# A change to a kernel

A Trainium2 kernel in Tile. Each change is traced through the code before it is run; then its result is given, and at the end why.

## The inputs

From the reference program:

~~~python
D_MODEL = 1024
BATCH = 1
SEQ = 256
DEPTH = 2
DEC_BATCH = 1
DEC_SEQ = 1024
PAST_LEN = 128
N_MIXERS = 2
N_GLA = (DEPTH + 1) // 2
N_SG = DEPTH // 2
GLA_HEADS = 4
GLA_DK = D_MODEL // 2
GLA_DV = D_MODEL
GLA_HK = GLA_DK // GLA_HEADS
GLA_HV = GLA_DV // GLA_HEADS
GLA_RANK = 16
GLA_TAU = 16.0
GLA_CHUNK = 64
SG_CHUNK = 128
SG_GROUPS = 4
SG_WIDTH = D_MODEL
SG_GD = SG_WIDTH // SG_GROUPS
FFN_HIDDEN = -(-8 * D_MODEL // 768) * 256
EPS = 1e-6
kernel_name = 'hybrid_gla_sgu_adaln_encoder'
_first_inputs = setup_inputs
_narrow_inputs = setup_inputs
~~~

The reference program's inputs, by name, type and shape:

~~~text
x_prompt: float32 [1, 256, 1024]
x_sample: float32 [1, 1024, 1024]
c_prompt: float32 [1, 1024]
c_sample: float32 [1, 1024]
norm_g: float32 [2, 4, 1024]
w_ada: float32 [2, 1024, 6144]
b_ada: float32 [2, 6144]
gla_w_in: float32 [1, 1024, 3072]
gla_w_gk1: float32 [1, 2, 1024, 16]
gla_w_gk2: float32 [1, 2, 16, 512]
gla_b_gk: float32 [1, 2, 512]
gla_g_head: float32 [1, 256]
gla_w_out: float32 [1, 1024, 1024]
sg_w_in: float32 [1, 1024, 2048]
sg_b_in: float32 [1, 2048]
sg_ln_g: float32 [1, 1024]
sg_ln_b: float32 [1, 1024]
sg_w_s: float32 [1, 4, 128, 128]
sg_b_s: float32 [1, 4, 128]
sg_w_out: float32 [1, 1024, 1024]
ffn_w_in: float32 [2, 1024, 5632]
ffn_w_out: float32 [2, 2816, 1024]
~~~

## The kernel

This version passes the check below. Parts that the changes do not touch are left out, as marked.

~~~python
from contextlib import ExitStack
import concourse.bass as bass
import concourse.tile as tile
from concourse import mybir
from concourse._compat import with_exitstack
from concourse.masks import make_identity
F32 = mybir.dt.float32
F32R = mybir.dt.float32r
U32 = mybir.dt.uint32
AF = mybir.ActivationFunctionType
ALU = mybir.AluOpType
PSUM = bass.MemoryType.PSUM
DRAM = bass.MemoryType.DRAM
D = 1024
KD = 8
NP = 256
NS = 1024
HID = 2816
NH = HID // 128
HEADS = 4
EPS = 1e-6
GELU_A = 0.7978845608028654
GELU_B = 0.044715 * GELU_A
BLK = {"A": 512, "B": 512, "C": 256}
COND = {"A": 0, "B": 0, "C": 1}
ORDER = ["C", "A", "B"]
DRING = 5
# ... lines 28 to 33 stand in the diff
    tc: tile.TileContext,
    x_prompt, x_sample, c_prompt, c_sample, norm_g, w_ada, b_ada,
    gla_w_in, gla_w_gk1, gla_w_gk2, gla_b_gk, gla_g_head, gla_w_out,
    sg_w_in, sg_b_in, sg_ln_g, sg_ln_b, sg_w_s, sg_b_s, sg_w_out,
    ffn_w_in, ffn_w_out, y_prompt, y_sample,
):
    nc = tc.nc
    pe, act, dve, pool, dma = nc.tensor, nc.scalar, nc.vector, nc.gpsimd, nc.sync.dma_start
    const = ctx.enter_context(tc.tile_pool(name="const", bufs=1))
    hp = ctx.enter_context(tc.tile_pool(name="hp", bufs=1))
    rawp = ctx.enter_context(tc.tile_pool(name="rawp", bufs=3))
    up = ctx.enter_context(tc.tile_pool(name="up", bufs=DRING))
    psp = ctx.enter_context(tc.tile_pool(name="psp", bufs=1, space=PSUM))
    drp = ctx.enter_context(tc.tile_pool(name="drp", bufs=1, space=DRAM))
    uid = [0]
    def nm(s):
        uid[0] += 1
        return f"{s}_{uid[0]}"
    def ps_mm(wide=True):
        ps_mm.i += 1
        if wide and ps_mm.i % 5 >= 2:
            return ps_so()
        return psp.tile([128, 512], F32, tag="mm", bufs=2, name=nm("pmm"))
    ps_mm.i = 0
    def ps_ax():
        return psp.tile([128, 512], F32, tag="ax", bufs=3, name=nm("pax"))
    def ps_so():
        return psp.tile([128, 512], F32, tag="so", bufs=3, name=nm("pso"))
# ... lines 62 to 64 left out
    pool.memset(ones_d, 1.0 / D)
# ... lines 66 to 68 left out
    vec2 = const.tile([128, 96], F32)
    mods = [const.tile([128, 6, 2, 8], F32, name=nm("mods")) for _ in range(2)]
    sct = const.tile([128, 2, 8], F32)
    V_NG, V_GK, V_SGB, V_GH, V_C = 0, 64, 72, 80, 82
    hhi = {b: hp.tile([128, KD, n], F32R, name=nm("hhi" + b)) for b, n in BLK.items()}
    hlo = {b: hp.tile([128, KD, n], F32R, name=nm("hlo" + b)) for b, n in BLK.items()}
# ... lines 75 to 81 stand in the diff
            self.ready = []
            self.pos = 0
            self.n = 0
            self.spare = None
            self.pair = None
        def raw(self, src, shape):
            raw = rawp.tile([128, 1024], F32, tag="raw", name=nm("raw"))
            if shape is None:
                dma(out=raw, in_=src)
            else:
# ... lines 92 to 98 stand in the diff
                hi, lo = both[:, 0, :], both[:, 1, :]
# ... lines 100 to 111 stand in the diff
            elif key[0] == "us":
                w = self.sums()
# ... lines 114 to 132 stand in the diff
        def next(self, key, ahead=2):
            self.ahead(1)
            k, hi, lo = self.ready.pop(0)
            assert k == key, (k, key)
            self.ahead(ahead)
            return hi, lo
    units = Units()
    class Work:
        def __init__(self):
            self.q = []
            self.credit = 0.0
        def push(self, gen):
            self.q.append(gen)
            return gen
        def tick(self, us):
            self.credit += us
            while self.q and self.credit > 0:
                try:
                    self.credit -= next(self.q[0])
                except StopIteration:
                    self.q.pop(0)
            if not self.q:
                self.credit = 0.0
        def drain(self, gen=None):
            while self.q and (gen is None or gen in self.q):
                g = self.q.pop(0)
                for _ in g:
                    pass
                if g is gen:
                    break
            self.credit = 0.0
    vec = Work()
    fill = Work()
    def drain_with(gen, other):
        while gen in vec.q:
            vec.tick(1.0)
            if other is not None:
                next(other, None)
    def tick(us, rate=0.7):
        vec.tick(us * rate)
        fill.tick(us)
    def cols(w, m, width=128, k0=0, kn=KD):
        v = w.rearrange("(k p) m -> p k m", p=128)
        return v[:, k0 : k0 + kn, m : m + width]
    def spec_cols(key, w, c0):
        units.specs.append((key, cols(w, c0), 128))
    def spec_half(key, w, c0, i):
        units.specs.append((key, cols(w, c0, 256, 4 * i, 4), 256))
# ... lines 181 to 183 left out
        spec_cols(("k", h), W_in, 512 + h * 128)
        for i in range(2):
            spec_half(("v", h, i), W_in, 1024 + h * 256, i)
        for i in range(2):
            spec_cols(("r", h, i), W_in, 2048 + h * 256 + i * 128)
    def spec_out(tag, w):
# ... lines 190 to 196 stand in the diff
            spec_cols(("a", L, j), wi, j * 128)
            spec_cols(("b", L, j), wi, HID + j * 128)
        for j in range(NPL, NH):
# ... lines 200 to 211 stand in the diff
    for hf in range(2):
        for i in range(4):
            units.specs.append((("sv", hf, i), cols(sg_w_in[0], 1024 + hf * 512, 512, 2 * i, 2), 512))
    for m in range(1, 8):
        spec_cols(("su", m), sg_w_in[0], m * 128)
    spec_out("so", sg_w_out[0])
    spec_ffn(1)
    def mm3(ps, w, blk, ks=range(KD)):
        hi, lo = w
        for k in ks:
            c = slice(k * 128, (k + 1) * 128)
            pe.matmul(ps, lhsT=hi[:, c], rhs=hhi[blk][:, k, :], start=(k == 0), stop=False)
            pe.matmul(ps, lhsT=hi[:, c], rhs=hlo[blk][:, k, :], start=False, stop=False)
            pe.matmul(ps, lhsT=lo[:, c], rhs=hhi[blk][:, k, :], start=False, stop=(k == KD - 1))
    def mm3_tok(ps, w2, blk, t0):
        i = 0
        for k in range(KD):
            whi, wlo = w2[k // 4]
            c = slice((k % 4) * 256, (k % 4 + 1) * 256)
            t = slice(t0, t0 + 128)
            for l, r in (
                (hhi[blk][:, k, t], whi[:, c]),
                (hlo[blk][:, k, t], whi[:, c]),
                (hhi[blk][:, k, t], wlo[:, c]),
            ):
                pe.matmul(ps, lhsT=l, rhs=r, start=(i == 0), stop=(i == 3 * KD - 1))
                i += 1
    def ada_group(L, g, wp, tag, nb, ahead=0, half=None):
        ps = ps_ax()
        pieces = [(k, hf) for k in range(KD) for hf in ((0,) if half is not None else (0, 1))]
        raws = []
        def load(i):
            k, hf = pieces[i]
            raw = wp.tile([128, 1024], F32, tag=tag, bufs=nb, name=nm("wada"))
            w = w_ada[L, k * 128 : (k + 1) * 128, g * 2048 : (g + 1) * 2048]
# ... lines 247 to 251 left out
        for i, (k, hf) in enumerate(pieces):
# ... lines 253 to 255 left out
            raw = raws[i]
# ... lines 257 to 299 left out
    def sq_add(acc, a, k, p):
        n = a.shape[-1]
        if k == 0:
            act.activation(acc, a, AF.Square)
        else:
            sq = p.tile([128, n], F32, tag="sq", name=nm("sq"))
            act.activation(sq, a, AF.Square)
            dve.tensor_add(acc, acc, sq)
    def rstd_of(acc, n, p, ones=ones_d, exp=False):
# ... lines 309 to 327 left out
    def apply_norm(blk, L, first, xt, r, keep=None, ks=range(KD)):
# ... lines 329 to 331 left out
        last = None
        for k in ks:
# ... lines 334 to 341 left out
            last = (k, u, sh)
# ... lines 343 to 348 left out
    def post_norm(blk, L, first, y, acc, xs, xd, p, acc2=None, pre=None):
# ... lines 350 to 352 left out
        kn = 512 // n
# ... lines 354 to 359 left out
        for k in range(KD):
            if k % kn == 0:
                xk = pre.pop(0)
# ... lines 363 to 376 left out
    def load_piece(p, src, blk, i):
        n = BLK[blk]
        kn = 512 // n
        t = p.tile([128, kn, n], F32, tag="xk", bufs=3, name=nm("xk"))
        dma(out=t, in_=src[blk][:, i * kn : (i + 1) * kn, :])
        return t
    def split_h(blk, k, a):
        act.copy(hhi[blk][:, k, :], a)
        dve.tensor_sub(hlo[blk][:, k, :], a, hhi[blk][:, k, :].bitcast(F32))
    def old_heads(blk, ld, hs=range(6)):
        kn = 512 // BLK[blk]
# ... lines 388 to 397 left out
    gl1 = tc.tile_pool(name="gl1", bufs=1, reuse_waits="tile")
# ... lines 399 to 403 left out
    def vproj(blk, wv, rate=1.0):
        nt = BLK[blk] // 128
        v = (g1p if blk != "B" else glp[0]).tile([128, nt, 256], F32, tag="v" + blk, name=nm("v"))
# ... lines 407 to 413 left out
    with tc.tile_pool(name="st", bufs=1, reuse_waits="tile") as st:
# ... lines 415 to 417 left out
        dma(out=rows1[V_C : V_C + 8, :], in_=c_sample.rearrange("a (k p) -> (a k) p", p=128))
        dma(out=rows1[V_C + 8 : V_C + 16, :], in_=c_prompt.rearrange("a (k p) -> (a k) p", p=128))
        dma(out=rows1[V_NG : V_NG + 64, :], in_=ngr)
        dma(out=rows1[V_GK : V_GK + 8, :], in_=gla_b_gk[0].rearrange("e (h p) -> (e h) p", p=128))
        dma(out=rows1[V_SGB : V_SGB + 8, :], in_=sg_b_in[0, 0:1024].rearrange("(k p) -> k p", p=128))
        dma(out=rows1[V_GH : V_GH + 2, :], in_=gla_g_head[0].rearrange("(k p) -> k p", p=128))
        dma(out=rows2, in_=b_ada.rearrange("l (k p) -> (l k) p", p=128))
# ... lines 425 to 432 left out
        src = {"A": (x_sample[0], 0), "B": (x_sample[0], 512), "C": (x_prompt[0], 0)}
# ... lines 434 to 436 left out
        def load_x(blk, tiles=None, bank=ps_mm):
# ... lines 438 to 443 left out
                a = rawp.tile([128, D], F32, tag="raw", name=nm("xtok"))
# ... lines 445 to 450 left out
                    (act.copy if hf or blk == "B" else dve.tensor_copy)(
                        t[:, 4 * hf : 4 * hf + 4, i * 128 : (i + 1) * 128], ps.rearrange("p (j t) -> p j t", j=4)
                    )
        class STP:
            def tile(self, shape, dt, tag, name):
                return st.tile(shape, dt, tag=tag, bufs=3 if tag == "r" else 2, name=name)
        stp = STP()
        accs = {}
        def norm_b():
            n = BLK["B"]
            acc = st.tile([128, n], F32, tag="accB", bufs=1, name=nm("acc"))
# ... lines 462 to 468 left out
        def squares(blk):
            accs[blk] = st.tile([128, BLK[blk]], F32, tag="acc" + blk, bufs=1, name=nm("acc"))
            for k in range(KD):
                sq_add(accs[blk], xt[blk][:, k, :], k, stp)
        class ADP:
            i = 0
            def tile(self, shape, dt, tag, bufs, name):
                self.i += 1
                return up.tile(shape, dt, tag=("uhi", "ulo")[self.i % 2], name=name)
# ... lines 478 to 485 left out
        raw = rawp.tile([128, 1024], F32, tag="raw", name=nm("raw"))
# ... lines 487 to 505 left out
        def gk1(ps, blk, ks=range(KD)):
# ... lines 507 to 511 left out
            tmp = stp.tile([128, BLK[blk]], F32, tag="sq", name=nm("g1t"))
# ... lines 513 to 522 left out
        def qk(blk, wq, wk, rate=0.7):
# ... lines 524 to 532 left out
        def products(i, blk, n=0):
# ... lines 534 to 569 left out
        vec.drain(gen_b)
        ps = ps_mm(False)
# ... lines 572 to 575 left out
    with tc.tile_pool(name="gl", bufs=1, reuse_waits="tile") as gl:
        glp[0] = gl
        NTQ = 6
# ... lines 579 to 589 left out
        raw = rawp.tile([128, 1024], F32, tag="raw", name=nm("raw"))
# ... lines 591 to 594 left out
        for e in range(2):
            hi, lo = w2[e]
# ... lines 597 to 601 left out
        def tq(n):
            return gl.tile([128, n], F32, tag="tq", bufs=NTQ, name=nm("tq"))
        def prep(h, e, blk, out):
# ... lines 605 to 613 left out
            t1, t2 = tq(n), tq(n)
# ... lines 615 to 623 left out
            if e == 0:
                dve.tensor_tensor_scan(t1, rm, t2, 0.0, ALU.mult, ALU.add)
                last = v1[:, :, 63:64]
            else:
                dve.tensor_tensor_scan(t1[:, ::-1], rm, t2[:, ::-1], 0.0, ALU.mult, ALU.add)
                last = v1[:, :, 0:1]
# ... lines 630 to 643 left out
            t3 = lambda a: a.rearrange("p (t c) -> p t c", c=128)
# ... lines 645 to 652 left out
            j0, j1 = (128, 0) if e == 0 else (0, 1)
# ... lines 654 to 661 left out
        def step(h, e, blk, pr):
# ... lines 663 to 667 left out
            tiles = list(range(nt)) if e == 0 else list(range(nt))[::-1]
# ... lines 669 to 682 left out
            for i in range(nt):
                for j in range(2):
                    c0 = i * 128 + j * 64
# ... lines 686 to 699 left out
            for j, i in enumerate(tiles):
                S = state[e]
                c0 = i * 128
                first = seq_first and j == 0
                last = seq_last and j == nt - 1
# ... lines 705 to 733 left out
            def tile(self, shape, dt, tag, name):
                return tq(shape[1])
        tqp = TQP()
        r_done = set()
        def rproj(h, pairs):
            ws = {}
            for d, blk in pairs:
# ... lines 741 to 744 left out
                hi, lo = ws[d]
# ... lines 746 to 756 left out
        def head_norm(blk):
# ... lines 758 to 760 left out
            acc = tq(n)
# ... lines 762 to 791 left out
        def old_load(blk):
            kn = 512 // BLK[blk]
# ... lines 794 to 799 left out
        RATES = (
# ... lines 801 to 803 left out
        for h in range(HEADS):
            if h > 0:
# ... lines 806 to 808 left out
                vec.drain()
# ... lines 810 to 819 left out
            vec.drain()
            fill.drain()
            pairs = [(d, b) for b in ORDER for d in range(2)] if h == 3 else [(d, b) for d in range(2) for b in ORDER]
            fill.push(rproj(h, pairs))
            for i, (e, blk) in enumerate(STEPS):
# ... lines 825 to 827 left out
                rate = RATES[h == 3][e][blk]
# ... lines 829 to 850 left out
            fill.drain()
# ... lines 852 to 856 left out
        vec.drain()
    gl1.__exit__(None, None, None)
    yp = ctx.enter_context(tc.tile_pool(name="yp", bufs=1, reuse_waits="tile"))
    bt = ctx.enter_context(tc.tile_pool(name="bt", bufs=2, reuse_waits="tile"))
    vec.push(old_heads("B", lambda k: load_piece(bt, og_dr[0], "B", k)))
    class Halves:
        def __init__(self, tiles, per):
            self.tiles, self.per = tiles, per
# ... lines 865 to 867 left out
    def ypart(blk, h, dt=F32, shape=None):
        return yp.tile(shape or [128, 4 if blk != "C" else KD, BLK[blk]], dt, tag=f"y{blk}{h}", name=nm("y"))
    def ytile(blk):
        hs = (0, 1) if blk != "C" else (0,)
        return Halves([ypart(blk, h) for h in hs], KD // len(hs))
    def acc_tile(blk):
        return bt.tile([128, BLK[blk]], F32, tag="acc" + blk, bufs=1, name=nm("acc"))
    y_of = {}
    def out_proj(tag, L, xs, xd):
        gens = {}
        for p, blks in enumerate((["C", "A"], ["B"])):
            ys = {b: ytile(b) for b in blks}
            acc = {b: acc_tile(b) for b in blks}
            if p == 0:
                order = [(m, "C") for m in range(4)] + [(m, "A") for m in range(4)]
# ... lines 883 to 886 left out
            for m, b in order:
                if m not in w:
                    w[m] = units.next((tag, p, m), 1 if p == 0 and m < 4 else 2)
                ps = ps_mm()[:, : BLK[b]]
                mm3(ps, w[m], b)
                act.copy(ys[b][:, m, :], ps)
                sq_add(acc[b], ys[b][:, m, :], m, bt)
                tick(5.2 * BLK[b] / 512, 1.0 if p else 0.9)
            if p == 0:
                vec.drain()
                fill.drain()
                units.ahead(2)
            y_of.update(ys)
            for b in blks:
                gens[b] = boundary(b, L, True, ys[b], acc[b], xs, xd)
                if p == 0:
                    vec.push(gens[b])
        return gens
    def boundary(blk, L, first, y, acc, xs, xd):
        if xd is None:
            yield from post_norm(blk, L, first, y, acc, xs, xd, bt)
            return
        acc2 = acc_tile(blk)
        yield from post_norm(blk, L, first, y, acc, xs, xd, bt, acc2)
        yield 1.5
# ... lines 912 to 920 stand in the diff
            dve.tensor_sub(lo, t[:, i, :], hi.bitcast(F32))
        def combos(ya, yb):
            a0, a1, b0, b1 = ya.tiles + yb.tiles
            sh = [col(md, 3, 0, 4 + i) for i in range(4)]
            dsh = bt.tile([128, 4], F32, tag="dsh", bufs=1, name=nm("dsh"))
            dve.tensor_sub(dsh, md[:, 3, 0, 4:8], md[:, 3, 0, 0:4])
            for i in range(4):
                dve.tensor_sub(b0[:, i, :], a0[:, i, :], b0[:, i, :])
                yield 0.7
                dve.scalar_tensor_tensor(out=a0[:, i, :], in0=a1[:, i, :], scalar=dsh[:, i : i + 1], in1=a0[:, i, :], op0=ALU.add, op1=ALU.subtract)
                yield 0.7
                dve.scalar_tensor_tensor(out=a1[:, i, :], in0=a1[:, i, :], scalar=sh[i], in1=b0[:, i, :], op0=ALU.add, op1=ALU.subtract)
                yield 0.7
                dve.scalar_tensor_tensor(out=b1[:, i, :], in0=b1[:, i, :], scalar=sh[i], in1=a1[:, i, :], op0=ALU.add, op1=ALU.subtract)
                yield 0.7
            for i in range(4):
                split_t(b0, hhi["A"][:, i, :], hlo["A"][:, i, :], i)
                yield 0.7
            T[2] = ypart("B", 0, F32R), ypart("C", 0, F32R, [128, 4, 512])
            T[3] = tuple(fp.tile([128, 4, 512], F32R, tag=f"t3{p}", name=nm("t3")) for p in "hl")
            for n, t in ((2, a1), (3, a0)):
# ... lines 942 to 951 stand in the diff
            hi, lo = w
            xh, xl = x
            for k in range(4):
                c = slice((4 * half + k) * 128, (4 * half + k + 1) * 128)
# ... lines 956 to 974 stand in the diff
            ada = None
            if L == 0 and blk == "B":
                ada = ada_group(1, 0, rawp, "raw", 3, 2)
            drain_with(gens_in[blk], ada)
            if ada is not None:
                fill.push(ada)
            if blk == "A":
                vec.push(gens_in["B"])
            if blk == "B":
                tp = vec.push(combos(*(y_of[b] for b in "AB")))
            for j in range(NPL):
# ... lines 986 to 998 stand in the diff
            a, c = ps_so(), ps_ax()
            t1 = bt.tile([128, 512], F32, tag="t", name=nm("c11"))
            u2 = bt.tile([128, 512], F32, tag="r", name=nm("u2"))
            seven(a, wa, 0, x_part("B", 0), True)
            act.copy(t1, a)
            tick(2.7, 0.7)
            seven(c, wa, 1, x_part("B", 1), True)
            dve.tensor_add(t1, t1, c)
            act.activation(t1, t1, AF.Silu)
            tick(2.7, 0.7)
            units.ahead(2)
            pc = ps_ax()[:, :256]
            mm3(pc, wa, "C")
            sc = bt.tile([128, 256], F32, tag="xk", bufs=3, name=nm("sc"))
            act.activation(sc, pc, AF.Silu)
            tick(2.9, 0.7)
            seven(a, ws, 1, T[2], False)
            act.copy(u2, a)
            tick(2.7, 0.7)
            b = psp.tile([128, 512], F32, tag="mm", bufs=2, name=nm("pmm"))
            seven(b, ws, 0, x_part("A", 0), True)
            c22 = bt.tile([128, 512], F32, tag="sq", name=nm("c22"))
            act.copy(c22, b)
# ... lines 1022 to 1116 stand in the diff
            dma(out=t, in_=src_row.partition_broadcast(128))
            return t
        bv = bc_row(sg_b_in[0, 1024:2048], 1024)
        lng = bc_row(sg_ln_g[0], 1024)
        bsb = sg.tile([128, 4, 128], F32)
        dma(out=bsb.rearrange("p g t -> p (g t)"), in_=sg_b_s[0].rearrange("g t -> (g t)").partition_broadcast(128))
# ... lines 1123 to 1125 left out
        def gelu2(x, out):
            w = x.shape[-1]
            t = bt.tile([128, w], F32, tag="sq", name=nm("ge"))
# ... lines 1129 to 1134 left out
        def sv_proj(hf, blk, wv, rate=0.8):
            nt = BLK[blk] // 128
            if blk not in vv:
                parts = ytile(blk).tiles
                vv[blk] = Halves([t.rearrange("p k n -> p (k n)").rearrange("p (t d) -> p t d", d=1024) for t in parts], 2)
            v = vv[blk]
            c = slice(hf * 512, (hf + 1) * 512)
            for i in range(nt):
                ps = ps_mm()
                t = slice(i * 128, (i + 1) * 128)
                for k in range(KD):
                    whi, wlo = wv[k // 2]
                    w = slice((k % 2) * 512, (k % 2 + 1) * 512)
                    pe.matmul(ps, lhsT=hhi[blk][:, k, t], rhs=whi[:, w], start=(k == 0), stop=False)
                    pe.matmul(ps, lhsT=hlo[blk][:, k, t], rhs=whi[:, w], start=False, stop=False)
                    pe.matmul(ps, lhsT=hhi[blk][:, k, t], rhs=wlo[:, w], start=False, stop=(k == KD - 1))
# ... lines 1151 to 1179 left out
        def ln_apply(blk, half, lnb):
            v = vv[blk]
            mv, rs = mvs[blk]
            c = slice(half * 512, (half + 1) * 512)
# ... lines 1184 to 1187 left out
        us = {}
        def u_pre(m, blk, w):
            n = BLK[blk]
            ps = ps_mm()[:, :n]
# ... lines 1192 to 1194 left out
            us[m, blk] = u
        def u_gelu(m):
            for blk in ORDER:
                gelu2(us[m, blk], us[m, blk])
                yield 1.3 * BLK[blk] / 512
        raw = rawp.tile([128, 1024], F32, tag="raw", name=nm("raw"))
        dma(out=raw[:, 0:512].rearrange("p (g s) -> p g s", g=4), in_=sg_w_s[0].rearrange("g t s -> t g s"))
        pw = ps_ax()
        for g in range(4):
            pe.transpose(pw[:, g * 128 : (g + 1) * 128], raw[:, g * 128 : (g + 1) * 128], ident)
        dve.tensor_copy(wst.rearrange("p g t -> p (g t)"), pw)
        w_u0 = units.next(("su", 0), 2)
        w0 = [units.next(("sv", 0, i), (2, 1, 1, 0)[i]) for i in range(4)]
        for blk in ORDER:
            ada = ada_group(1, 1, rawp, "raw", 3, 2) if blk == "B" else None
            drain_with(nxt[blk], ada)
# ... lines 1211 to 1218 stand in the diff
                units.ahead(1)
            sv_proj(0, blk, w0)
        for blk in ORDER:
            vec.push(gelu_v(blk, 0))
        vec.push(u_gelu(0))
        w1 = [units.next(("sv", 1, i), (2, 1, 1, 0)[i]) for i in range(4)]
        for ib, blk in enumerate(ORDER):
            sv_proj(1, blk, w1)
            vec.push(gelu_v(blk, 1))
            vec.push(ln_stats(blk))
        lnb = bc_row(sg_ln_b[0], 1024)
        for half in range(2):
            for blk in ORDER:
                vec.push(ln_apply(blk, half, lnb))
        def u_proj(m, blk, w):
            u_pre(m, blk, w)
            u = us[m, blk]
            gelu2(u, u)
            tick(5.2 * BLK[blk] / 512, 0.7)
        def spatial(m, blk, spill=True):
# ... lines 1239 to 1241 left out
            ps = ps_ax()[:, :n]
            for i in range(nt):
                pe.matmul(ps[:, i * 128 : (i + 1) * 128], lhsT=vv[blk][:, i, m * 128 : (m + 1) * 128], rhs=wst[:, g, :], start=True, stop=True)
            t = bt.tile([128, n], F32, tag="t", name=nm("sp"))
# ... lines 1246 to 1249 left out
            u = us[m, blk]
            dve.scalar_tensor_tensor(out=u, in0=u, scalar=0.5, in1=t, op0=ALU.mult, op1=ALU.mult)
            if spill:
                dma(out=og_dr[1][blk][:, m, :], in_=u)
        def reload(blk):
            n = BLK[blk]
            kn = 512 // n
            pre = [load_piece(bt, og_dr[1], blk, 0)]
            yield 0.3
            for i in range(6 // kn):
# ... lines 1260 to 1262 left out
                for j in range(kn):
                    split_h(blk, i * kn + j, a[:, j, :])
                    yield 0.6 * n / 512
        def tail(blk):
            for m in (6, 7):
                spatial(m, blk, spill=False)
                split_h(blk, m, us[m, blk])
                yield 2.0 * BLK[blk] / 512
        for m in range(1, 6):
            w = units.next(("su", m))
            if m == 1:
                for blk in ORDER:
                    u_pre(1, blk, w)
                    tick(5.2 * BLK[blk] / 512, 1.0)
                while len(vec.q) > 3:
                    vec.drain(vec.q[0])
                vec.q.insert(0, u_gelu(1))
            else:
                for blk in ORDER:
                    u_proj(m, blk, w)
            if m == 2:
                vec.drain(vec.q[0]) if len(vec.q) > 3 else None
            if m == 5:
                vec.drain()
            for blk in ORDER:
                spatial(m - 1, blk)
        for blk in ORDER:
            spatial(5, blk)
        w67 = [units.next(("su", m)) for m in (6, 7)]
        for blk in ORDER:
            for m in (6, 7):
                u_proj(m, blk, w67[m - 6])
            vec.push(reload(blk))
            vec.push(tail(blk))
        vec.drain()
# ... lines 1298 to 1304 stand in the diff
            for j in range(4):
                pe.transpose(ps[:, j * 128 : (j + 1) * 128], y[:, hf * 4 + j, i * 128 : (i + 1) * 128], ident)
            act.copy(ot[:, hf * 512 : (hf + 1) * 512], ps)
        def rows_out(blk, y):
            d, o = dst[blk]
            for i in range(BLK[blk] // 128):
                ot = rawp.tile([128, D], F32, tag="raw", name=nm("ot"))
                for hf in range(2):
                    emit(blk, y, i, ot, hf)
                    yield 0.7
                dma(out=d[o + i * 128 : o + (i + 1) * 128, :], in_=ot)
        def rows_c():
            ts = []
            for hf in range(2):
                t = rawp.tile([128, 4, 256], F32, tag="raw", name=nm("xc"))
# ... lines 1320 to 1326 stand in the diff
                    for j in range(4):
                        pe.transpose(ps[:, j * 128 : (j + 1) * 128], ts[hf][:, j, i * 128 : (i + 1) * 128], ident)
                    act.copy(ots[i][:, hf * 512 : (hf + 1) * 512], ps)
                    yield 0.6
            fin["ots"] = ots
        def rows_y(y, tiles, ks):
            for k in ks:
                for i, ps in enumerate(tiles):
                    pe.transpose(ps[:, (k % 4) * 128 : (k % 4 + 1) * 128], y[:, k, i * 128 : (i + 1) * 128], ident)
        def ffn1_each(blk, m, y):
            if blk != "C":
                return
            act.activation(y[:, m, :], y[:, m, :], AF.Copy, scale=col(mods[1], 5, 1, m))
            if m == 6:
                vec.drain(fin["rows_c"])
                fin["t0"] = [ps_ax() for _ in range(2)]
                rows_y(y, fin["t0"], range(4))
        def finish_c(y, acc):
            d, o = dst["C"]
            ots = fin["ots"]
            t1 = [ps_mm() for _ in range(2)]
            rows_y(y, t1, range(4, 7))
            ms = ps_ax()[:, 0:2]
            for i in range(2):
                pe.matmul(ms[:, i : i + 1], lhsT=acc[:, i * 128 : (i + 1) * 128], rhs=ones_d[:, 0:1], start=True, stop=True)
            rows_y(y, t1, [7])
            r = newton(ms, 2, fp)
            for hf, ts in enumerate((fin["t0"], t1)):
                for i, ps in enumerate(ts):
                    c = slice(hf * 512, (hf + 1) * 512)
                    dve.scalar_tensor_tensor(out=ots[i][:, c], in0=ps, scalar=r[:, i : i + 1], in1=ots[i][:, c], op0=ALU.mult, op1=ALU.add)
                    dma(out=d[o + i * 128 : o + (i + 1) * 128, c], in_=ots[i][:, c])
        fin = {}
        def ffn1_done(blk, y, acc):
            fin[blk] = y
            if blk == "C":
                vec.drain()
                finish_c(y, acc)
                return
            vec.push(post_norm(blk, 1, False, y, acc, x_dr[3], None, bt))
# ... lines 1367 to 1374 stand in the diff
    "x_prompt", "x_sample", "c_prompt", "c_sample", "norm_g", "w_ada", "b_ada",
    "gla_w_in", "gla_w_gk1", "gla_w_gk2", "gla_b_gk", "gla_g_head", "gla_w_out",
    "sg_w_in", "sg_b_in", "sg_ln_g", "sg_ln_b", "sg_w_s", "sg_b_s", "sg_w_out",
    "ffn_w_in", "ffn_w_out",
]
_OUTS = [((1, 256, 1024), "float32"), ((1, 1024, 1024), "float32")]
def kernel(**inputs):
# ... lines 1382 to 1388 left out
    for name in _INS:
        a = _np.ascontiguousarray(inputs[name])
        arrays[f"in_{name}_dram"] = a
        args.append(nc.dram_tensor(f"in_{name}_dram", a.shape, _mybir.dt.from_np(a.dtype), kind="ExternalInput").ap())
    for i, (shape, dtype) in enumerate(_OUTS):
        dt = _mybir.dt.from_np(_np.dtype(dtype))
        args.append(nc.dram_tensor(f"out_{i}_dram", shape, dt, kind="ExternalOutput").ap())
# ... lines 1396 to 1399 left out
~~~

## The check

Each version is built for the chip and then run in the instruction-level simulator with its race detector on. The run must end, and the outputs must be finite and agree with the reference within bounds. A version can fail by a data race, a semaphore race, a deadlock, NaN or inf, wrong values, a read of memory that it has not written, or a refusal by the build. The simulator fills memory that was never written with NaN and refuses most reads of bytes that still belong to an earlier tile. Tile gives a tile its slot at its first write; tiles of one tag take their slots in the order in which the code first writes them, while other ready work may be reordered; a deadlock over slots is found when the kernel is built.

## Change 1, to the kernel above

~~~diff
--- before.py
+++ after.py
@@ -28,6 +28,8 @@
 END_RATE = 1.05
 VR = 1.2
 NPL = 2
+NK = NH // 2
+RUNS = "1674253"
 @with_exitstack
 def encoder_kernel(
     ctx: ExitStack,
@@ -75,7 +77,9 @@
     x_dr = [{b: drp.tile([128, KD, n], F32, name=nm("xdr" + b)) for b, n in BLK.items()} for _ in range(4)]
     r_dr = [{b: drp.tile([128, 2, n], F32, name=nm("rdr" + b)) for b, n in BLK.items()} for _ in range(2)]
     og_dr = [{b: drp.tile([128, KD, n], F32, name=nm("ogdr" + b)) for b, n in BLK.items()} for _ in range(2)]
-    g_dr = [{b: drp.tile([128, NH, n], F32, name=nm("gdr" + b)) for b, n in BLK.items()} for _ in range(2)]
+    g_dr = [drp.tile([128, NH, 256], F32, name=nm("gdr")) for _ in range(2)]
+    t_dr = [{o: drp.tile([128, NK, 512], F32, name=nm("tdr" + o)) for o in RUNS} for _ in range(2)]
+    s_dr = [drp.tile([128, NK, 4, 512], F32, name=nm("sdr")) for _ in range(2)]
     class Units:
         def __init__(self):
             self.specs = []
@@ -92,7 +96,7 @@
                 a, b = src.shape[1], src.shape[2]
                 dma(out=raw[:, : a * b].rearrange("p (a b) -> p a b", b=b), in_=src)
             return raw
-        def parts(self, raw, pair=False):
+        def parts(self, raw, pair=False, n=1024):
             self.n += pair
             if pair and self.n % 6 == 0:
                 both = self.spare()
@@ -100,12 +104,13 @@
             else:
                 hi = up.tile([128, 1024], F32R, tag="uhi", name=nm("uhi"))
                 lo = up.tile([128, 1024], F32R, tag="ulo", name=nm("ulo"))
-            act.copy(hi, raw)
-            dve.tensor_sub(lo, raw, hi.bitcast(F32))
+            act.copy(hi[:, :n], raw[:, :n])
+            dve.tensor_sub(lo[:, :n], raw[:, :n], hi[:, :n].bitcast(F32))
             return hi, lo
         def load(self):
             key, src, shape = self.specs[self.pos]
             self.pos += 1
+            n = 1024
             if key[0] == "ua":
                 self.pair = [self.raw(x, 128) for x in src]
                 w = self.pair[0]
@@ -114,19 +119,22 @@
             elif key[0] == "ub":
                 w = self.pair[1]
             elif key[0] == "ut":
-                w = self.sum[:, 2:4, :].rearrange("p s c -> p (s c)")
+                w = self.pair[0]
             else:
                 w = self.raw(src, shape)
-            self.ready.append((key, *self.parts(w, key[0][0] == "u")))
+                if shape is not None:
+                    n = src.shape[1] * src.shape[2]
+            self.ready.append((key, *self.parts(w, key[0][0] == "u", n)))
         def sums(self):
             a, b = self.pair
-            s = self.sum = self.sum_tile()
+            s = self.sum_tile()
             a1, a2, b1, b2 = a[:, 0:512], a[:, 512:1024], b[:, 0:512], b[:, 512:1024]
-            dve.tensor_add(s[:, 0, :], b1, b2)
-            dve.tensor_sub(s[:, 1, :], s[:, 0, :], a1)
-            dve.tensor_sub(s[:, 2, :], a1, b1)
-            dve.tensor_sub(s[:, 3, :], a2, s[:, 1, :])
-            return s[:, 0:2, :].rearrange("p s c -> p (s c)")
+            s1, s2 = s[:, 0, :], s[:, 1, :]
+            dve.tensor_add(s1, b1, b2)
+            dve.tensor_sub(s2, s1, a1)
+            dve.tensor_sub(a1, a1, b1)
+            dve.tensor_sub(a2, a2, s2)
+            return s.rearrange("p s c -> p (s c)")
         def ahead(self, n):
             while len(self.ready) < n and self.pos < len(self.specs):
                 self.load()
@@ -190,7 +198,12 @@
         for p in range(2):
             for m in range(8):
                 spec_cols((tag, p, m), w, m * 128)
-    CHUNKS = [(0, 2)] + [(j, 4) for j in range(2, NH, 4)]
+    CEND = 4
+    def part_w(L, o, k, n):
+        if o in "124":
+            w = ffn_w_out[L].rearrange("(k t p) (h c) -> t h p k c", t=2, p=128, h=2)
+            return w[0 if o == "1" else 1, 1 if o == "4" else 0][:, k : k + n, :]
+        return s_dr[L][:, k : k + n, "6735".index(o), :]
     def spec_ffn(L):
         wi, wo = ffn_w_in[L], ffn_w_out[L]
         for j in range(NPL):
@@ -200,12 +213,20 @@
             pair = (cols(wi, j * 128), cols(wi, HID + j * 128))
             for u in ("ua", "us", "ub", "ut"):
                 units.specs.append(((u, L, j), pair, None))
-        for j0, kn in CHUNKS[:-1]:
-            w = 1024 // kn
-            for m0 in range(0, 1024, w):
-                units.specs.append((("o", L, j0, m0), cols(wo, m0, w, j0, kn), w))
-        for j in range(CHUNKS[-1][0], NH):
-            units.specs.append((("o", L, j), wo[j * 128 : (j + 1) * 128, :], None))
+        def runs(ops):
+            for o in ops:
+                for k in range(0, NK, 2):
+                    units.specs.append((("p", L, o, k), part_w(L, o, k, min(2, NK - k)), 512))
+        def rows():
+            for j in range(NH):
+                units.specs.append((("o", L, j), wo[j * 128 : (j + 1) * 128, :], None))
+        if L == 0:
+            runs(RUNS[:5])
+            rows()
+            runs(RUNS[5:])
+        else:
+            runs(RUNS)
+            rows()
     spec_out("go", gla_w_out[0])
     spec_ffn(0)
     spec_cols(("su", 0), sg_w_in[0], 0)
@@ -912,9 +933,9 @@
         r = rstd_of(acc2, BLK[blk], bt)
         yield 2.3 * BLK[blk] / 512
         yield from apply_norm(blk, L if first else L + 1, not first, y, r)
-    def ffn_in(L, gens_in, fp):
+    def ffn_in(L, gens_in, fp, t_in):
         md = mods[L]
-        gd = g_dr[L]
+        td = t_dr[L]
         T = {}
         def split_t(t, hi, lo, i):
             act.copy(hi, t[:, i, :])
@@ -942,10 +963,42 @@
                 for i in range(4):
                     split_t(t, T[n][0][:, i, :], T[n][1][:, i, :], i)
                     yield 0.7
+        def combo4(yb):
             T[4] = ypart("A", 1, F32R), fp.tile([128, 4, 512], F32R, tag="t4l", name=nm("t4"))
             for i in range(4):
-                split_t(b1, T[4][0][:, i, :], T[4][1][:, i, :], i)
+                split_t(yb.tiles[1], T[4][0][:, i, :], T[4][1][:, i, :], i)
                 yield 0.7
+        def rights(k, a, b, c, d):
+            for o, t in (("1", a), ("2", c), ("3", d)):
+                dma(out=td[o][:, k, :], in_=t)
+            x = bt.tile([128, 512], F32, tag="r", name=nm("x"))
+            dve.tensor_sub(x, b, a)
+            dma(out=td["5"][:, k, :], in_=x)
+            yield 1.4
+            dve.tensor_sub(b, d, b)
+            dma(out=td["7"][:, k, :], in_=b)
+            yield 1.4
+            dve.tensor_add(a, b, a)
+            dma(out=td["6"][:, k, :], in_=a)
+            yield 1.4
+            dve.tensor_sub(c, a, c)
+            dma(out=td["4"][:, k, :], in_=c)
+            yield 1.4
+        def lefts():
+            w = ffn_w_out[L].rearrange("(k t p) (h c) -> k p t h c", t=2, p=128, h=2)
+            for k in range(NK):
+                for c0 in (0, 256):
+                    t = both[:, 2:4, :].rearrange("p i (u c) -> p (i u) c", u=2)
+                    for i in range(2):
+                        dma(out=t[:, 2 * i : 2 * i + 2, :], in_=w[k][:, i, :, c0 : c0 + 256])
+                    yield 5.0
+                    dve.tensor_add(t[:, 3, :], t[:, 1, :], t[:, 3, :])
+                    dve.tensor_sub(t[:, 1, :], t[:, 0, :], t[:, 1, :])
+                    yield 1.0
+                    dve.tensor_sub(t[:, 0, :], t[:, 3, :], t[:, 0, :])
+                    dve.tensor_sub(t[:, 2, :], t[:, 2, :], t[:, 0, :])
+                    dma(out=s_dr[L][:, k, :, c0 : c0 + 256], in_=t)
+                    yield 3.0
         def x_part(blk, h):
             return tuple(t[blk][:, 4 * h : 4 * h + 4, :] for t in (hhi, hlo))
         def seven(ps, w, half, x, start):
@@ -956,19 +1009,21 @@
                 for l, r in ((hi, xh), (hi, xl), (lo, xh)):
                     pe.matmul(ps, lhsT=l[:, c], rhs=r[:, k, :], start=start, stop=(k == 3 and l is lo), skip_group_check=True)
                     start = False
-        def store(blk, j, s):
-            dma(out=gd[blk][:, j, :], in_=s)
-        def plain(blk, j, w, part, s=None):
+        def store_c(j, s):
+            dma(out=g_dr[L][:, j, :], in_=s)
+        def plain(blk, j, w, part, s):
             n = BLK[blk]
-            ps = (ps_mm() if s is None or blk != "C" else ps_ax())[:, :n]
+            ps = (ps_mm() if part == 0 or blk != "C" else ps_ax())[:, :n]
             mm3(ps, w, blk)
             if part == 0:
-                s = bt.tile([128, n], F32, tag="sq", name=nm("s"))
                 act.activation(s, ps, AF.Silu)
             else:
                 dve.tensor_mul(s, s, ps)
-                store(blk, j, s)
-            return s
+                if blk == "C":
+                    store_c(j, s)
+        first = fp.tile([128, 4, 512], F32, tag="t4l", name=nm("g0"))
+        first_c = fp.tile([128, NPL, 256], F32, tag="t3h", name=nm("gc"))
+        place = {"A": first[:, 0:2, :], "B": first[:, 2:4, :], "C": first_c}
         ua, ub = [], []
         for ib, blk in enumerate(ORDER):
             us_ = 5.4 * BLK[blk] / 512
@@ -986,13 +1041,19 @@
                 if ib == 0:
                     ua.append(units.next(("a", L, j), 2))
                     ub.append(units.next(("b", L, j), 1))
-                s = plain(blk, j, ua[j], 0)
+                s = place[blk][:, j, :]
+                plain(blk, j, ua[j], 0, s)
                 tick(us_, 0.8)
                 plain(blk, j, ub[j], 1, s)
                 tick(us_, 0.8)
         vec.drain(tp)
+        vec.push(rights(0, *(first[:, i, :] for i in (0, 2, 1, 3))))
+        vec.push(combo4(y_of["B"]))
+        vec.drain()
         units.spare = lambda: ypart("B", 1, F32R, [128, 2, 1024])
-        units.sum_tile = lambda: ypart("A", 0)
+        both = ypart("A", 0)
+        units.sum_tile = lambda: both[:, 0:2, :]
+        fill.push(lefts())
         for j in range(NPL, NH):
             last = j == NH - 1
             wa, ws, wb, wt = [units.next((u, L, j), 0) for u in ("ua", "us", "ub", "ut")]
@@ -1022,95 +1083,174 @@
             tick(2.7, 0.7)
             if not last:
                 units.ahead(3)
+            else:
+                t_in(2, 2)
+            vec.drain()
             seven(a, wt, 0, T[3], False)
             dve.tensor_add(c22, c22, a)
             tick(2.7, 0.7)
             pc = ps_ax()[:, :256]
             mm3(pc, wb, "C")
             dve.tensor_mul(sc, sc, pc)
-            store("C", j, sc)
+            store_c(j, sc)
             tick(2.9, 0.7)
-            if last:
-                gl = vec.push(g_load(L, 0))
-            else:
+            if not last:
                 units.ahead(4)
             seven(a, wb, 1, T[4], False)
-            dve.tensor_mul(t1, t1, a)
-            store("B", j, t1)
+            gb = t1 if j % 2 else bt.tile([128, 512], F32, tag="accB", bufs=1, name=nm("gb"))
+            dve.tensor_mul(gb, t1, a)
             tick(2.7, 0.7)
             seven(b, wt, 1, x_part("A", 1), False)
             t2 = bt.tile([128, 512], F32, tag="xk", bufs=3, name=nm("c12"))
             dve.tensor_add(t2, u2, b)
             act.activation(t2, t2, AF.Silu)
-            dve.tensor_mul(t2, t2, c22)
-            store("A", j, t2)
+            ga = t2 if j % 2 else bt.tile([128, 512], F32, tag="accA", bufs=1, name=nm("ga"))
+            dve.tensor_mul(ga, t2, c22)
+            if j % 2:
+                vec.push(rights(j // 2, *even, ga, gb))
+            else:
+                even = ga, gb
             tick(2.7, 0.7)
+        vec.drain()
+        fill.drain()
         units.ahead(2)
-    def g_load(L, c):
-        j0, kn = CHUNKS[c]
-        for blk in ("B", "A", "C"):
-            n = BLK[blk]
-            per = 512 // n
-            for i in range(0, kn, per):
-                t = bt.tile([128, per, n], F32, tag="xk", bufs=3, name=nm("gk"))
-                dma(out=t, in_=g_dr[L][blk][:, j0 + i : j0 + i + per, :])
-                yield 0.1
-                for q in range(per):
-                    split_h(blk, (j0 + i + q) % 8, t[:, q, :])
-                    yield 0.7 * n / 512
-    def ffn_out(L, done, each=None):
-        ys, acc = {b: ytile(b) for b in BLK}, {}
-        def product(ws, blk, m, c, at):
-            j0, kn = CHUNKS[c]
-            n = BLK[blk]
-            ps = ps_mm()[:, :n]
-            for i in range(kn):
-                hi, lo, cs = at(i)
-                k = (j0 + i) % 8
-                pe.matmul(ps, lhsT=hi[:, cs], rhs=hhi[blk][:, k, :], start=(i == 0), stop=False)
-                pe.matmul(ps, lhsT=hi[:, cs], rhs=hlo[blk][:, k, :], start=False, stop=False)
-                pe.matmul(ps, lhsT=lo[:, cs], rhs=hhi[blk][:, k, :], start=False, stop=(i == kn - 1))
-            yk = ys[blk][:, m, :]
-            if c == 0:
-                act.copy(yk, ps)
+    class Rights:
+        def __init__(self, L):
+            self.L, self.got, self.n, self.pool = L, [], 0, None
+        def upto(self, loads, splits):
+            last = NK * len(RUNS)
+            while self.n + len(self.got) < min(loads, last):
+                i = self.n + len(self.got)
+                t = (bt if self.pool is None else self.pool).tile(
+                    [128, 512], F32, tag="xk" if self.pool is None else "tl", bufs=3 if self.pool is None else 4, name=nm("tl"))
+                dma(out=t, in_=t_dr[self.L][RUNS[i // NK]][:, i % NK, :])
+                self.got.append(t)
+            while self.n < min(splits, last):
+                t = self.got.pop(0)
+                hi, lo = self.place(self.n)
+                act.copy(hi, t)
+                dve.tensor_sub(lo, t, hi.bitcast(F32))
+                self.n += 1
+        def place(self, i):
+            blk, k = ("B", "A")[i // 8 % 2], i % 8
+            return hhi[blk][:, k, :], hlo[blk][:, k, :]
+    def ffn_out(L, rights, pool_, done, each=None):
+        ys, acc, n_sq = {b: ytile(b) for b in BLK}, {}, {b: 0 for b in BLK}
+        rights.pool = pool_
+        count = [0]
+        def squares(blk, m):
+            if n_sq[blk] == 0:
+                acc[blk] = acc_tile(blk)
+            sq_add(acc[blk], ys[blk][:, m, :], n_sq[blk], bt)
+            n_sq[blk] += 1
+        def out(o, m, ps):
+            a, b = ys["A"], ys["B"]
+            lo, up = (slice(None), m, slice(None)), (slice(None), 4 + m, slice(None))
+            if o == "1":
+                act.copy(a[lo], ps)
+            elif o == "6":
+                dve.tensor_add(b[lo], a[lo], ps)
+            elif o == "7":
+                dve.tensor_add(b[up], b[lo], ps)
+            elif o == "4":
+                dve.tensor_sub(a[up], b[up], ps)
+                squares("A", 4 + m)
+            elif o == "2":
+                dve.tensor_add(a[lo], a[lo], ps)
+                squares("A", m)
+            elif o == "5":
+                dve.tensor_add(b[lo], b[lo], ps)
+                dve.tensor_add(b[up], b[up], ps)
+                squares("B", 4 + m)
             else:
-                dve.tensor_add(yk, yk, ps)
-        for c, (j0, kn) in enumerate(CHUNKS[:-1]):
-            vec.drain()
-            gl = vec.push(g_load(L, c + 1))
-            w = 1024 // kn
-            for m0 in range(0, 1024, w):
-                u = units.next(("o", L, j0, m0), 2)
-                for blk in ("B", "A", "C"):
-                    for m in range(m0 // 128, (m0 + w) // 128):
-                        cs = lambda i, m=m: (*u, slice(i * w + m * 128 - m0, i * w + m * 128 - m0 + 128))
-                        product(u, blk, m, c, cs)
-                        tick(0.69 * kn * BLK[blk] / 512, 0.7)
-        vec.drain()
-        c = len(CHUNKS) - 1
-        j0, kn = CHUNKS[c]
-        us = [units.next(("o", L, j0 + i), 3 - i) for i in range(kn)]
-        for blk in ["A", "B", "C"] if L == 1 else ORDER:
-            acc[blk] = acc_tile(blk)
-            rate = END_RATE if each is not None and blk == "C" else 0.7
+                dve.tensor_add(b[lo], b[lo], ps)
+                squares("B", m)
+        def run(o):
+            banks = [ps_mm() for _ in range(4)]
+            for k in range(NK):
+                i = count[0]
+                rights.upto(i + 8, i + 5)
+                if k % 2 == 0:
+                    hi, lo = units.next(("p", L, o, k), 2)
+                th, tl = rights.place(i)
+                for m, ps in enumerate(banks):
+                    c = slice(k % 2 * 512 + m * 128, k % 2 * 512 + (m + 1) * 128)
+                    pe.matmul(ps, lhsT=hi[:, c], rhs=th, start=(k == 0), stop=False)
+                    pe.matmul(ps, lhsT=hi[:, c], rhs=tl, start=False, stop=False)
+                    pe.matmul(ps, lhsT=lo[:, c], rhs=th, start=False, stop=(k == NK - 1))
+                    if k == NK - 1:
+                        out(o, m, ps)
+                count[0] += 1
+                tick(2.7, 0.7)
+        got = []
+        def c_load(loads, splits):
+            while len(got) < min(loads, NK):
+                t = pool_.tile([128, 2, 256], F32, tag="tl", bufs=4, name=nm("gk"))
+                dma(out=t, in_=g_dr[L][:, 2 * len(got) : 2 * len(got) + 2, :])
+                got.append([t, False])
+            for i in range(min(splits, NK)):
+                if not got[i][1]:
+                    for q in range(2):
+                        split_h("C", (2 * i + q) % 8, got[i][0][:, q, :])
+                    got[i][1] = True
+        def c_mm(ps, w, cs, k, start, stop):
+            hi, lo = w
+            th, tl = hhi["C"][:, k % 8, :], hlo["C"][:, k % 8, :]
+            pe.matmul(ps, lhsT=hi[:, cs], rhs=th, start=start, stop=False, skip_group_check=True)
+            pe.matmul(ps, lhsT=hi[:, cs], rhs=tl, start=False, stop=False, skip_group_check=True)
+            pe.matmul(ps, lhsT=lo[:, cs], rhs=th, start=False, stop=stop, skip_group_check=True)
+        def run_c():
+            y = ys["C"]
+            n = NH - (CEND if each is not None else 0)
+            banks = [ps_mm() for _ in range(4)]
+            for k in range(n):
+                c_load(k // 2 + 4, k // 2 + 3)
+                w = units.next(("o", L, k), 2)
+                for m in range(KD):
+                    ps = banks[m // 2][:, m % 2 * 256 : m % 2 * 256 + 256]
+                    c_mm(ps, w, slice(m * 128, (m + 1) * 128), k, k == 0 and m % 2 == 0, k == n - 1)
+                    if k == n - 1:
+                        if m % 2:
+                            act.copy(y.tiles[0][:, m - 1 : m + 1, :].rearrange("p m n -> p (m n)"), banks[m // 2])
+                            if each is None:
+                                for i in (m - 1, m):
+                                    squares("C", i)
+                tick(2.9, 0.7)
+            if each is None:
+                return
+            ws = [units.next(("o", L, n + i), 3 - i) for i in range(CEND)]
             for m in range(KD):
-                product(us, blk, m, c, lambda i: (*us[i], slice(m * 128, (m + 1) * 128)))
-                sq_add(acc[blk], ys[blk][:, m, :], m, bt)
-                if each is not None:
-                    each(blk, m, ys[blk])
-                tick(0.69 * kn * BLK[blk] / 512, rate)
-            done(blk, ys[blk], acc[blk])
+                ps = ps_mm()[:, :256]
+                for i in range(CEND):
+                    c_mm(ps, ws[i], slice(m * 128, (m + 1) * 128), n + i, i == 0, i == CEND - 1)
+                dve.tensor_add(y[:, m, :], y[:, m, :], ps)
+                squares("C", m)
+                each("C", m, y)
+                tick(2.9 * CEND / 8, END_RATE)
+        for o in RUNS[:5]:
+            run(o)
+        done("A", ys["A"], acc["A"])
+        if each is None:
+            run_c()
+            done("C", ys["C"], acc["C"])
+        for o in RUNS[5:]:
+            run(o)
+        done("B", ys["B"], acc["B"])
+        if each is not None:
+            run_c()
+            done("C", ys["C"], acc["C"])
         units.ahead(3)
     gens = out_proj("go", 0, x_dr[0], x_dr[1])
     units.ahead(3)
     nxt = {}
     def ffn0_done(blk, y, acc):
         nxt[blk] = boundary(blk, 0, False, y, acc, x_dr[1], x_dr[2])
-        if blk != "B":
-            vec.push(nxt[blk])
+        vec.push(nxt[blk])
+    rights = Rights(0)
     with tc.tile_pool(name="f0", bufs=1, reuse_waits="tile") as fp:
-        ffn_in(0, gens, fp)
-    ffn_out(0, ffn0_done)
+        ffn_in(0, gens, fp, rights.upto)
+    with tc.tile_pool(name="o0", bufs=1, reuse_waits="tile") as fo:
+        ffn_out(0, rights, fo, ffn0_done)
     with tc.tile_pool(name="sg", bufs=1, reuse_waits="tile") as sg:
         def bc_row(src_row, n):
             t = sg.tile([128, n], F32, tag="bc", bufs=2, name=nm("bc"))
@@ -1211,8 +1351,6 @@
             if ada is not None:
                 fill.push(ada)
                 fill.push(ada_group(1, 2, rawp, "raw", 3))
-            if blk == "A":
-                vec.push(nxt["B"])
             u_pre(0, blk, w_u0)
             tick(5.2 * BLK[blk] / 512, 0.7)
             if blk == "B":
@@ -1298,7 +1436,10 @@
         fill.drain()
     gens = out_proj("so", 1, x_dr[2], x_dr[3])
     units.ahead(3)
+    rights = Rights(1)
     with tc.tile_pool(name="f1", bufs=1, reuse_waits="tile") as fp:
+        ffn_in(1, gens, fp, rights.upto)
+    with tc.tile_pool(name="o1", bufs=1, reuse_waits="tile") as fp:
         dst = {"A": (y_sample[0], 0), "B": (y_sample[0], 512), "C": (y_prompt[0], 0)}
         def emit(blk, y, i, ot, hf):
             ps = ps_mm()
@@ -1320,7 +1461,7 @@
                 dma(out=t, in_=x_dr[3]["C"][:, 4 * hf : 4 * hf + 4, :])
                 ts.append(t)
             yield 2.0
-            ots = [fp.tile([128, D], F32, tag=f"t3{p}", name=nm("ot")) for p in "hl"]
+            ots = [fp.tile([128, D], F32, tag=f"ot{i}", name=nm("ot")) for i in range(2)]
             for hf in range(2):
                 for i in range(2):
                     ps = ps_ax()
@@ -1367,8 +1508,7 @@
             if blk == "B":
                 fin["rows_c"] = vec.push(rows_c())
             vec.push(rows_out(blk, y))
-        ffn_in(1, gens, fp)
-        ffn_out(1, ffn1_done, ffn1_each)
+        ffn_out(1, rights, fp, ffn1_done, ffn1_each)
         fill.drain()
         vec.drain()
 _INS = [
~~~

### Trace

1. The hunks in order.
   - `NK = 11` and `RUNS` are added.
   - DRAM `g_dr` shrinks to C only; `t_dr` and `s_dr` are added.
   - `parts`, `load` and `sums` take a width `n`, and the sums are formed in place in `raw` tiles.
   - The specs gain `("p", L, o, k)` units and one row unit per `j`.
   - `ffn_in` gains `rights`, `lefts` and `combo4`, places the first tiles in `first` and `first_c`, and uses the bt tags accA and accB.
   - `Rights` is a ring of 16 slots over `hhi`/`hlo` of B and A.
   - `ffn_out` holds four `ps_mm` banks per `run` and per `run_c`.
   - `ffn0_done` now pushes every block; pools o0 and o1 are added; the layer-1 row output keeps `emit` with `ps_mm`.

2. Is the seven-product scheme right? Take R11=a, R12=b, R21=c, R22=d.
   - `rights` stores 1:a, 2:c, 3:d, 5:b-a, 7:d-b, 6:d-b+a, 4:(d-b+a)-c.
   - In `lefts`, t index 2i+u gives t0=A11, t1=A21, t2=A12, t3=A22. The four updates give t3=A21+A22, t1=A11-A21, t0=t3-A11, t2=A12-t0.
   - The index `"6735"` maps 6→t0, 7→t1, 3→t2, 5→t3.
   - `out` builds b_lo=P1+P6, b_up=b_lo+P7, a_up=b_up-P4, a_lo=P1+P2. It then adds P5 to both b halves and P3 to b_lo.
   - These are the Winograd sums. The algebra closes.

3. In-place sums: the load order is ua, us, ub, ut. `ua` has split `pair[0]` before `sums` overwrites `a1` and `a2`; `ub` reads the untouched `pair[1]`; `ut` reads `pair[0]` as changed. The last "p" unit has k=10 and n=1, hence 512 columns, and `run` reads only columns 0 to 511 there. This closes.

4. Who writes `t_dr` and `s_dr` before they are read? `rights(0)` covers j=0,1. Each odd j from 3 to 21 pushes `rights(j // 2)`, which is 1 to 10. `vec.drain()` and `fill.drain()` stand at the end of `ffn_in`, and the "6" loads are emitted later. `t_in(2, 2)` reads rows 0 and 1 of "1", written long before. This closes.

5. Ring reuse: does `Rights` share its slots with anything still running? `place(i)` gives B for i in 0–7 and A for 8–15, repeating to i=76. Slots 56–63 and 72–76 are therefore A.
   - `done("A", ...)` comes after five runs, at count 55. The last `upto(62, 59)` has already split i=55..58, of which 56..58 lie in `hhi["A"]` k=0..2.
   - In layer 0, `ffn0_done("A")` pushes `boundary`, which ends in `apply_norm("A", ...)`. Its writes stand in left-out lines. But `u_pre(0, "A", w_u0)`, behind `drain_with(nxt[blk], ada)`, needs the normalised block in `hhi["A"]`.
   - `run_c` then ticks 22 × 2.9 × 0.7 ≈ 44.7 units of that queue before run "5" reads slots 56..58.
   - Later `upto` calls write A k=4..7 and k=0..4 again. Whichever comes last destroys the other's bytes. Tile orders the accesses, so this is not a race, but the values would be wrong. This suspicion stays open as a fault.

6. PSUM banks in `run`: `ps_mm` gives tag "mm" (2 slots) for counter residues 0 and 1, and "so" (3 slots) for 2, 3, 4. Four consecutive calls hold either 1 mm + 3 so, or 2 mm + 2 so. One slot of the five is left until the last k. Alone this fits.

7. What else calls `ps_mm` while four banks are held? `emit` begins `ps = ps_mm()`, and `rows_out` is ticked from `vec`. In layer 1, `done("B", ...)` pushes `post_norm`, `rows_c()` and `rows_out("B")`. Then `run_c` opens four banks and loops n = 22 - 4 = 18 times with `tick(2.9, 0.7)`, 2.03 units a trip, 36.5 in all.
   - `rows_c` costs 2.0 + 4 × 0.6 = 4.4. The post_norm yields are left out. As a bound, emission starts before trip 14 if that cost is below about 24.
   - The `out_proj` ticks give 8 × 5.2 = 41.6 units for the C and A boundaries, which include `apply_norm` as well. That suggests a post_norm near 15, so emits start near trip 9 or 10.
   - Each emit costs 0.7, so about three fall in each trip.

8. The slots by hand.
   - Banks at residues 1,2,3,4: the emits take residue 0 (free mm), 1 (the same mm slot after its copy), then 2. That is "so" with all three slots held, and it is hf=0 of the second `ot`.
   - Banks at 2,3,4,0: the second emit blocks, and the third, which opens the next `ot`, blocks too.
   - Banks at 3,4,0,1: emits 4 and 5 block on mm, and emit 5 opens the third `ot`.
   - Banks at 4,0,1,2: emit 3 blocks on mm and opens the second `ot`.
   - Banks at 0,1,2,3: emits 2 and 3 block, and emit 3 opens the second `ot`.
   - Within five emits a new `ot` therefore has its first `act.copy` behind a transpose with no slot.

9. Can the run still finish and free the banks? The blocked transposes alone could be overtaken by the matmuls. But `ot` is `rawp.tile(..., tag="raw")`, and the weight rows of `units.next(("o", L, k), 2)` are loaded into the same tag. Tiles of one tag are first written in code order.
   - Rows loaded after the blocked `ot` cannot be written until `act.copy(ot[:, ...], ps)` is placed.
   - That copy needs the PSUM slot, and the slot is freed only after the copy at `k == n - 1`, i.e. trip 17.
   - Trip 17 needs a row whose raw tile comes after `ot`. At trip 10 only rows to 12 have been requested, so rows 13 to 17 are behind.
   - The cycle is weight row → `ot` → bank → last matmul → weight row. Other ready work does not break it.

10. The same for `rows_out("A")` during runs "5" and "3" (1.89 a trip). Emits at trip 6 or later of a run are harmless, since at k=6 units 8 and 10 are already requested. Emits in trips 0 to 5 close the same cycle. This depends on the unseen yields.

11. The old code held one `ps_mm` tile per product, released before the tick, so an emit never met a bank held over later loads. `ps_ax` users (`rows_c`, `ada_group`) have their own three slots and do not join the cycle.

12. Remaining places. `c_load` splits at most k+5 rows ahead in a ring of 8, which fits. In `run_c` the two halves of a bank start only at `m % 2 == 0`. The Trainium skill's PSUM page says a first_mm clears the bits of the whole bank, so the second half overwrites and then adds; this closes. `first` (tag t4l) is read by `rights(0)`, which is queued before `combo4` takes that slot; this closes.

13. Ranking. The slot cycle of steps 7 to 9 is met while the kernel is built, before any value exists. It needs the layer-1 emits to fall within `run_c` before its last loads, which the credits make likely. The overwritten `hhi["A"]` of step 5 would show only in simulation, as wrong values, if the build went through. The forecast is a deadlock over the raw and PSUM slots, with wrong values second.

Verdict before the run: it deadlocks (chance of passing: 4 in 100).

### Result

The version deadlocked.

~~~text
DeadlockException: Deadlock detected!
Tile pso_3296_23053 (needed by I-23054, InstMatmult from kernel.py::1447) is waiting for a slot of tag 'so' of pool 'psp' (bufs=3); all of that tag's slots are held by pso_3232_22620, pso_3233_22621, pso_3234_22622.
Tile pmm_3309_23147 (needed by I-23148, InstMatmult from kernel.py::1447) is waiting for a slot of tag 'mm' of pool 'psp' (bufs=2); all of that tag's slots are held by pmm_3231_22619, pmm_3304_23109.
If the tiles on a line above must be live at the same time, raise bufs= for their tag or give some of them another tag.
  line 1536, in kernel: with _tile.TileContext(nc) as tc:
~~~

## Trying a fix

Steps 7 to 9 found it: held pmm_3231 and pso_3232 to pso_3234 are one run's banks; pso_3296 and pmm_3309 are `emit` tiles (line 1447). `emit` must leave mm/so; `ps_ax` is apart. Step 5's overwrite is mended too: `place` keeps slots from 56 in B.

~~~diff
--- before.py
+++ after.py
@@ -1133,5 +1133,5 @@
                 self.n += 1
         def place(self, i):
-            blk, k = ("B", "A")[i // 8 % 2], i % 8
+            blk, k = ("B", "A")[i // 8 % 2 if i < 56 else 0], i % 8
             return hhi[blk][:, k, :], hlo[blk][:, k, :]
     def ffn_out(L, rights, pool_, done, each=None):
@@ -1443,5 +1443,5 @@
         dst = {"A": (y_sample[0], 0), "B": (y_sample[0], 512), "C": (y_prompt[0], 0)}
         def emit(blk, y, i, ot, hf):
-            ps = ps_mm()
+            ps = ps_ax()
             for j in range(4):
                 pe.transpose(ps[:, j * 128 : (j + 1) * 128], y[:, hf * 4 + j, i * 128 : (i + 1) * 128], ident)
~~~

Emits now share three ax slots with `rows_c`; `fin["t0"]` holds two only after the last weight request, leaving one for the remaining emits. No ax holder waits on the four banks. From slot 56 on, B is a ring of 8 with splits at most 4 ahead of the read, so slot i - 8 is already used and the normalised A survives. The risk is a ps_mm call or a space limit in left-out lines. Chance of passing: 77 in 100.

The patched version passed the check.

The run confirms that the patched version builds and passes; it was not run on a chip. Moving `emit` to "ax" cures the fault for the check and gives up only the mm/so slots for row output. The `place` hunk was not tested alone. "Step 5's overwrite" rests on left-out lines of `apply_norm`, so it is not a proven fault. Using B for every slot would be another way to keep the ring out of `hhi["A"]`.

## Why change 1 failed

The deciding rule is that tiles of one tag are first written in code order. It comes from the check's stated terms; the message prints only the PSUM waits, so the link through tag "raw" is read from the code. The `emit` line is old. It was protected because `product` copied or added its single `ps` out before the tick.

On a chip. The build stops while the instructions are being ordered, so no program exists and nothing reaches a chip.

The trace in hindsight. The forecast reached the real cause; steps 7 to 9 decided it, and the residue case "1,2,3,4" is the one printed.

Step 1 is false where it says that `sums` takes a width `n` and that the sums are formed in place in `raw` tiles. Only `parts` takes `n`, `load` sets it as a local, and `sums` has no such argument. Of the four sums, `s1` and `s2` go to the tile from `sum_tile`; only `a1` and `a2` are overwritten in the raw tile. Step 5 is false in "write A k=4..7": slot 59 is next, so k=3..7. Step 12 is false in "at most k+5 rows ahead": splits reach row k+5, 5 rows ahead.

Step 7's trip estimate guesses at left-out yields; the result shows the emits did fall among held banks, though the message does not name the loop, `run` or `run_c`, that opened them. Step 10's variant during runs "5" and "3" stays open. Step 5's overwritten `hhi["A"]` was never run without the deadlock, and rests partly on left-out lines of `apply_norm`; the patched version lacks it, as `place` keeps slots from 56 on in B.

To carry over. When a change holds several PSUM tiles across a loop that loads weights and ticks a background queue, check whether the queue takes the same PSUM tags and first-writes tiles of the tag the weights load into.
